# A change to a kernel

A Trainium2 kernel in raw Bass. Each change is traced through the code before it is run; then its result is given, and at the end why.

## The inputs

From the reference program:

~~~python
D_MODEL = 1024
BATCH = 1
SEQ = 256
DEPTH = 1
GRID_W = 64
CTX_LEN = 256
N_MIXERS = 4
N_MOD = 6
EPS = 1e-6
FFN_HIDDEN = -(-8 * D_MODEL // (3 * 256)) * 256
GLA_HEADS = 4
GLA_QK = D_MODEL // 2
GLA_VD = D_MODEL
GLA_DK = GLA_QK // GLA_HEADS
GLA_DV = GLA_VD // GLA_HEADS
GLA_RANK = 16
GLA_GATE_NORM = 16.0
GLA_CHUNK = 64
GLA_IN = 2 * GLA_QK + GLA_VD + D_MODEL + 2 * GLA_RANK
HY_SHORT = 3
HY_BANDS = 16
HY_EMB = 1 + 2 * HY_BANDS
HY_FILTER_DIM = 64
HY_DECAY_TARGET = 1e-2
HY_FAST_DECAY = 0.3
HY_SLOW_DECAY = 1.5
ML_HEADS = 4
ML_INNER = 2 * D_MODEL
ML_DH = ML_INNER // ML_HEADS
ML_BLOCK = 4
ML_NBLOCKS = ML_INNER // ML_BLOCK
ML_CONV = 3
ML_CHUNK = 64
S5_GROUP = 16
S5_GROUPS = D_MODEL // S5_GROUP
S5_STATE = 64
S5_DT_MIN = 1e-3
S5_DT_MAX = 1e-1
N_GLA = (DEPTH + 3) // N_MIXERS
N_HY = (DEPTH + 2) // N_MIXERS
N_ML = (DEPTH + 1) // N_MIXERS
N_S5 = DEPTH // N_MIXERS
DEPTH_2 = 2
HEAD_DIM = 64
ROPE_THETA = 10000.0
RMS_EPS = 1e-6
QBLK = 128
NEG_INF = -1e30
def setup_inputs(seed=0):
    out = dict(first_inputs(seed))
    for name, value in second_inputs(seed + 1).items():
        if name != "x":
            out[name + "_2"] = value
    return out
def setup_inputs(seed=0):
    import zlib
    import numpy as np
    out = dict(_drawn_inputs(seed))
    spreads = {}
    factors = {'gla_norm_g': 5.087, 'ev_q_norm_2': 7.09, 'ev_kv_norm_2': 3.753}
    for name, (base, spread) in spreads.items():
        noise = np.random.default_rng([zlib.crc32(name.encode()), seed]).standard_normal(out[name].shape)
        drawn = base * np.exp(spread * noise) if base else spread * noise
        out[name] = jnp.asarray(drawn.astype(out[name].dtype))
    for name, factor in factors.items():
        out[name] = (out[name] * factor).astype(out[name].dtype)
    return out
~~~

## The kernel

This version passes the check below. Parts that the changes do not touch are left out, as marked.

~~~python
from contextlib import ExitStack
import numpy as np
import concourse.bass as bass
from concourse import mybir
ACT = mybir.ActivationFunctionType
ALU = mybir.AluOpType
F32 = mybir.dt.float32
F32R = mybir.dt.float32r
BF16 = mybir.dt.bfloat16
U32 = mybir.dt.uint32
AX = mybir.AxisListType.X
P = 128
SEQ = 256
NT = SEQ // P
D = 1024
KD = D // P
# ... lines 17 to 21 left out
FF = 2816
FFC = FF // P
# ... lines 24 to 26 left out
NA_H, MLA_H, OD_H = 8, 8, 16
# ... lines 28 to 80 left out
def program(nc, a, out):
    with ExitStack() as ctx:
        def sb(name, shape, dt=F32):
            return ctx.enter_context(nc.sbuf_tensor(name, shape, dt))
        def sem(name):
            return ctx.enter_context(nc.semaphore(name))
        bank = [ctx.enter_context(nc.psum_tensor(f"bank{i}", [P, 512], F32)) for i in range(8)]
# ... lines 88 to 91 left out
        def over(name, where, at, words):
            return nc.alloc_sbuf_tensor_at(name, [P, words], F32R, offset=areas[where] + 4 * at)
        pool = area("weight_pool", POOL)
        work = area("work", 21504)
# ... lines 96 to 117 left out
        def view(t, at, *dims):
            n = 1
            for d in dims:
                n *= d
            v = t[:, at:at + n]
            if len(dims) == 2:
                return v.rearrange("p (a b) -> p a b", b=dims[1])
            if len(dims) == 3:
                return v.rearrange("p (a b c) -> p a b c", b=dims[1], c=dims[2])
            if len(dims) == 4:
                return v.rearrange("p (a b c d) -> p a b c d", b=dims[1], c=dims[2], d=dims[3])
            return v
        def dilated(v):
            return v.rearrange("p (a m s) -> p s m a", m=4, s=4)
        def by_sma(v):
            return v.rearrange("p (s m a) -> p s m a", m=4, s=4)
# ... lines 134 to 137 left out
        gla_high = [over(f"gla_w{j}_high", "weight_pool", 14336 + SLOT * j, SLOT) for j in range(2)]
        gla_low = [over(f"gla_slot{j}_low", "weight_pool", SLOT * j, SLOT) for j in range(SLOTS)]
        G1 = view(work, 0, 2, GH, 512)
        G2 = view(work, 4096, 2, GH, 512)
        qd = view(work, 8192, 2, GH, SEQ)
        kd = view(work, 10240, 2, GH, SEQ)
# ... lines 144 to 147 left out
        qT = view(work, 14336, GH, SEQ)
        vG = view(work, 15360, 4, GLA_V)
        rG = view(work, 19456, NT, D)
        keT = view(hTs, 0, 2, GH, 4, P)
        reset = work[:, 19200:21504]
# ... lines 153 to 159 stand in the diff
            return work[:, 4096 + at:4608 + at] if i < 4 else xn[:, 0, at:at + 512] if i < 8 else hTs[:, at:at + 512]
        def slice_bank(i, turned):
            return bank[(0 if 4 <= i < 8 else 4) + 2 * turned + i % 2]
        def slice_weights(i, k):
            if i == 10:
                return view(work, 16384, KD, 512)[:, k, :]
            return pv(L["mod", i, k // 4])[:, k % 4, :]
        hT = view(hTs, 0, KD, SEQ)
        normT = view(work, 16384, KD, SEQ)
        act_a = view(work, 16384, 2, 512)
        act_s = view(work, 19456, 2, 512)
        hT2 = [view(over(f"hT_{w}", "hT", 2048 * i, 2048), 0, KD, SEQ) for i, w in enumerate(("high", "low"))]
        mid2 = [view(over(f"hidden_{w}", "work", 17408 + 1024 * i, 1024), 0, 2, 512) for i, w in enumerate(("high", "low"))]
        ffU = [[over(f"ffn_up{j}_{w}", "work", at + 2048 * i, 2048) for i, w in enumerate(("high", "low"))]
               for j, at in enumerate((10240, 0))]
        ffD = [[over(f"ffn_down{j}_{w}", "work", at + 4096 + 1024 * i, 1024) for i, w in enumerate(("high", "low"))]
               for j, at in enumerate((10240, 0))]
        mlU = [[over(f"mlp_up{j}_{w}", "work", 8192 * j + 2048 * i, 2048) for i, w in enumerate(("high", "low"))] for j in range(2)]
        mlD = [[over(f"mlp_down{j}_{w}", "work", 8192 * j + 4096 + 2048 * i, 2048) for i, w in enumerate(("high", "low"))]
               for j in range(2)]
        odW = [[over(f"od_w{j}_{w}", where, at + 3072 * i, 3072) for i, w in enumerate(("high", "low"))]
               for j, (where, at) in enumerate((("weight_pool", 9216), ("work", 6656)))]
        evC = [[over(f"ev_c{i}_{w}", where, at + step * i, 1664) for w, where, at, step in (("high", "work", 8192, 2048), ("low", "weight_pool", 12288, 1664))]
# ... lines 183 to 185 left out
        evW = [[over(f"ev_w{i}_high", "work" if i < 5 else "normed", hi, SLOT), over(f"ev_w{i}_low", "weight_pool", lo, SLOT)] for i, (lo, hi) in enumerate(EV_CHUNKS)]
        nabias = view(work, 0, NA_H, NT, SEQ)
        qkN = view(work, 4096, 8, SEQ)
        vN = view(work, 6144, NT, NA_H * HD)
        vM = view(work, 7168, NT, MLA_H * HD)
        qM = view(work, 8192, MLA_H, SEQ)
        kM = view(work, 10240, MLA_H, SEQ)
# ... lines 193 to 207 left out
        odT = view(work, 12800, KD, SEQ)
        frow = consts[:, C_OM:C_OM + D]
        na_mask = view(consts, C_NM, NT, SEQ)
# ... lines 211 to 213 left out
        place = view(consts, C_PM, NT, SEQ)
        gmask = consts[:, C_GM:C_GM + 2 * P].bitcast(U32).rearrange("p (z i) -> p z i", z=2)
        names = """c_loaded vecs_loaded consts_loaded x_loaded ctx_loaded small_loaded gain_loaded gate_w_loaded table_copied bias_loaded final_loaded stored
            pool_zeroed zero_ready silc_zeroed dve_init vec_ps vec_cols silu_done mod_rows mod_loaded mod_copied mod_turned mod_cols eff_ready
# ... lines 218 to 224 stand in the diff
            mk_ps mk_out mv_ps mv_out mq_ps mq_rot mqT_ps mqT_out bias_ready
            s_ps max_ready prob_ready prob_scaled pT_ps pT_ready pv_ps o_out
            od_ps od_raw od_v rot_ready qkT_ps qkT_out out_ready
            w_used out_used act_chain dve_chain""".split()
        s = {n: sem(n) for n in names}
        class Load:
            pass
        loads, landed = [], {}
        def plan(key, at, parts, free, ring=None):
            e = Load()
            size = sum(int(np.prod(sh)) for _, sh, _ in parts)
# ... lines 236 to 245 stand in the diff
                    e.after[b.free[0]] = max(b.free[1], e.after.get(b.free[0], 0))
            loads.append(e)
            return e
        def pv(e, i=0):
            off, sh, _ = e.parts[i]
            return view(pool, e.at + off, *sh)
# ... lines 252 to 264 left out
        L = {}
# ... lines 266 to 273 left out
        def ring_weights(c):
# ... lines 275 to 277 left out
            if len(key) == 2:
                ring_chunk(key, (KD, 256), gin[:, :, col + 256 * i:col + 256 * i + 256], GLA_USED[c])
# ... lines 280 to 288 left out
        for i in (8, 9):
            for half in range(2):
                L["mod", i, half] = plan(f"mod{i}_{half}", 4096 * (i - 8) + 2048 * half,
                                         [(0, (4, 512), mod_v[:, 4 * half:4 * half + 4, i, :])], ("mod_rows", i + 1),
                                         ring=f"w_ring{2 * (i - 8) + half}")
# ... lines 294 to 299 stand in the diff
            if f == 2:
                for half in range(2):
                    L["mod", 11, half] = plan(f"mod11_{half}", 8192 + 2048 * half,
                                              [(0, (4, 512), mod_v[:, 4 * half:4 * half + 4, 11, :])], ("mod_rows", 12),
                                              ring=f"w_ring{(4, 0)[half]}")
            L["ffn"].append(plan(f"ffn{f % FF_RING}", FB * (f % FF_RING),
                                 [(0, (KD, P), fin[:, :, 0, f, :]), (1024, (KD, P), fin[:, :, 1, f, :]),
                                  (2048, (D,), fout[:, f, :])], ("loD_ready", f + 1), ring=f"w_ffn{f % FF_RING}"))
        L["c"] = plan("ev_c", 12288, [(0, (KD, 416), evin[:, :, 1536:1952])], ("c_ps", 2), ring="w_ring0")
        for i in range(4):
            L["qk", i] = plan(f"ev_qk{i}", (15616, 0, 2048, 4096)[i], [(0, (KD, 256), evin[:, :, 256 * i:256 * i + 256])], ("qk_ps", 2 * i + 2), ring=f"w_ring{i + 1}")
        L["va"] = plan("ev_v", 6144, [(0, (KD, 512), evin[:, :, 1024:1536])], ("vn_ps", 2), ring="w_ffn0")
        L["ukv"] = plan("ev_ukv", 10240, [(0, (1, 1024), ukv)], ("mv_ps", 2), ring="w_ffn1")
        L["uq"] = plan("ev_uq", 11264, [(0, (2, 768), uq)], ("mq_ps", 4), ring="w_ffn2")
# ... lines 314 to 357 left out
        U_OD = NA_H + MLA_H
        @block.sync
        def _(sp):
            def fetch(e):
                for name, value in e.after.items():
                    sp.wait_ge(s[name], value)
                for off, sh, src in e.parts:
                    sp.dma_start(view(pool, e.at + off, *sh), src).then_inc(e.sem, 16)
            def fetch_ring(bundles, ring, parts_of, first=0):
# ... lines 367 to 369 left out
                with sp.Fori(0, rounds - 1) as i:
                    for j in range(ring):
                        e = bundles[j]
                        sp.wait_ge(s[e.free[0]], i * ring + e.free[1])
                        for (off, sh, _), src in zip(e.parts, parts_of(i + 1, j)):
                            sp.dma_start(view(pool, e.at + off, *sh), src).then_inc(e.sem, 16)
# ... lines 376 to 391 left out
            sp.dma_start(view(work, 16384, KD, 512), mod_v[:, :, 10, :]).then_inc(s["mod_loaded"], 16)
# ... lines 393 to 409 left out
        def _(g):
# ... lines 411 to 421 left out
            def gate_rows(n):
                g.wait_ge(s["eff_ready"], 3 + 2 * n)
                g.dma_start(gates[n].rearrange("(k p) -> p k", p=P), eff[:, 3 + n, :], allow_slow_non_contiguous=True).then_inc(s["rows_out"], 16)
                g.wait_ge(s["rows_out"], 16 * n + 16)
                g.dma_start(rows[:, n, :], gates[n].partition_broadcast(P)).then_inc(s["rows_in"], 16)
            g.wait_ge(s["gain_loaded"], 16)
            g.wait_ge(s["silu_r"], 4)
            for t in range(NT):
# ... lines 430 to 435 stand in the diff
            gate_rows(1)
            g.wait_ge(s["w_used"], FFC)
            for t in range(NT):
# ... lines 439 to 448 left out
            g.wait_ge(s["o_out"], 8 + OD_PAIRS)
            g.dma_start(frow, a["norm_final_2"].partition_broadcast(P)).then_inc(s["final_loaded"], 16)
        @block.scalar
        def _(act):
# ... lines 453 to 469 left out
            def mod_copy(i):
# ... lines 471 to 473 left out
                act.activation(slice_rows(i), slice_bank(i, 0)[:, :], ACT.Copy).then_inc(s["mod_copied"], 1)
            def norm_stats(n, src, ready, count, before=None):
# ... lines 476 to 478 left out
                for t in range(NT):
# ... lines 480 to 482 left out
                    act.activation(stat[:, at + 2:at + 3], stat[:, at:at + 1], ACT.Sqrt, bias=eps, scale=1.0 / D).then_inc(s["std_ready"], 1)
# ... lines 484 to 497 left out
            def raw_square(n, t, count):
                act.wait_ge(s["res_ready"], count)
                at = NS + 6 * n + t
                act.activation(work[:, 20480:20480 + D], res[:, t, :], ACT.Square, accum_out=stat[:, at:at + 1]).then_inc(s["mean_ready"], 1)
# ... lines 502 to 509 left out
            def high(dst, e, off, landed_at, done):
                act.wait_ge(e.sem, landed_at)
                act.activation(dst[:, :], pool[:, e.at + off:e.at + off + dst.shape[1]], ACT.Copy).then_inc(s[done], 1)
# ... lines 513 to 520 left out
            def gla_split_high(c):
                e = L[GLA_CHUNKS[c]]
                act.wait_ge(e.sem, e.value)
                if c >= 2:
                    act.wait_ge(s[GLA_USED[c - 2][0]], GLA_USED[c - 2][1])
                act.activation(gla_high[c % 2][:, :], pool[:, e.at:e.at + SLOT], ACT.Copy).then_inc(s["gla_hi"], 1)
# ... lines 527 to 576 left out
                   .then_inc(s["silu_r"], 1)
            for zh in range(1, 8, 2):
                act.wait_ge(s["keT_ps"], zh + 1)
# ... lines 580 to 585 stand in the diff
            for t in range(NT):
                act.wait_ge(s["o_sum"], 2 * t + 2)
                act.activation(stat[:, 24 + 4 * t:28 + 4 * t], stat[:, 16 + 4 * t:20 + 4 * t], ACT.Sqrt, bias=eps, scale=1.0 / GDV)\
# ... lines 589 to 601 stand in the diff
            high(ffD[0][0], ffn[0], 2048, ffn[0].value, "hiD_ready")
            def y_stats(n, t):
                act.wait_ge(*((s["y_half"], n + 1) if t == 0 else y_done(n)))
                for b in (2 * t, 2 * t + 1):
                    act.activation(work[:, 20480 + 512 * (b % 2):20992 + 512 * (b % 2)], bank[b][:, :], ACT.Square,
                                   accum_out=stat[:, 32 + b:33 + b]).then_inc(s["y_square"], 1)
                act.wait_ge(s["y_square"], 4 * n + 2 * t + 2)
                chain(act.activation(stat[:, 36 + t:37 + t], stat[:, 33 + 2 * t:34 + 2 * t], ACT.Identity, bias=eps, scale=1.0 / D))
                act.activation(stat[:, 38 + t:39 + t], stat[:, 32 + 2 * t:33 + 2 * t], ACT.Sqrt, bias=stat[:, 36 + t:37 + t], scale=1.0 / D)\
                   .then_inc(s["y_std"], 1)
# ... lines 612 to 619 left out
            act.wait_ge(s["out_used"], 2)
            high(ffU[1][0], ffn[1], 0, ffn[1].value, "hiU_ready")
            def ffn_step(f, j, n_up, n_down, landed_at):
                act.wait_ge(s["ff_ps"], f + 1)
# ... lines 624 to 626 left out
                if n_up:
                    e = ffn[(j + 2) % FF_RING]
                    high(ffU[j % 2][0], e, 0, landed_at + STEP_F * ((j + 2) // FF_RING), "hiU_ready")
                if n_down:
# ... lines 631 to 633 left out
                    high(ffD[(j + 1) % 2][0], e, 2048, landed_at + STEP_F * ((j + 1) // FF_RING), "hiD_ready")
            STEP_F = 16 * 3
            for f in range(FF_RING):
                ffn_step(f, f, True, True, STEP_F)
            with act.Fori(0, FF_LOOPS - 1) as i:
                for j in range(FF_RING):
                    ffn_step(i * FF_RING + (FF_RING + j), j, True, True, i * STEP_F + 2 * STEP_F)
            for f in range(FF_LOOPS * FF_RING, FFC):
                ffn_step(f, f % FF_RING, f + 2 < FFC, f + 1 < FFC, (FF_LOOPS + 1) * STEP_F)
                if f >= FFC - 3 and f < FFC - 1:
                    half = f - (FFC - 3)
                    if half:
                        act.wait_ge(s["ff_ps"], FFC - 1)
                    high(evC[half][0], L["c"], 1664 * half, L["c"].value, "ev_hi")
            act.activation(stat[:, 92:93], eps, ACT.Sqrt)
            for t in range(NT):
                y_stats(1, t)
            raw_square(3, 0, 3)
            raw_high(3, lambda k: vecB[:, VB_MIX + k:VB_MIX + k + 1])
            raw_square(3, 1, 4)
            act.activation(stat[:, NS + 20:NS + 22], stat[:, NS + 18:NS + 20], ACT.Sqrt, bias=eps, scale=1.0 / D).then_inc(s["std_ready"], 1)
            def ev_high(i):
# ... lines 656 to 658 left out
                high(evW[i][0], e, SLOT * max(i - 4, 0), e.value, "ev_hi")
# ... lines 660 to 681 left out
            for t in range(NT):
                act.wait_ge(s["mv_ps"], t + 1)
                act.activation(vM[:, t, :], bank[2 + t][:, :], ACT.Copy).then_inc(s["mv_out"], 1)
            act.activation(stat[:, 92:93], eps, ACT.Exp)
            def exp_unit(u, j, halves, scale, col):
# ... lines 687 to 694 left out
                ins.then_inc(s["prob_ready"], 1)
            def turned_unit(u, j, free):
# ... lines 697 to 699 left out
                act.activation(probT[:, j % 2, :], bank[5 + j % 2][:, :], ACT.Copy).then_inc(s["pT_ready"], 1)
            def ev_exp(u):
# ... lines 702 to 709 left out
                ins.then_inc(s["prob_ready"], 1)
            def ev_turned(u):
# ... lines 712 to 714 left out
                act.activation(evT[:, u % 4, :], bank[5 + u % 2][:, :], ACT.Copy).then_inc(s["pT_ready"], 1)
            for q in range(U_OD // 2 + 1):
# ... lines 717 to 721 left out
                if q == 0:
                    act.wait_ge(s["vn_ps"], 2)
                    act.activation(vN[:, 1, :], bank[7][:, :], ACT.Copy, scale=stat[:, NS + 23:NS + 24]).then_inc(s["vn_act"], 1)
# ... lines 725 to 729 left out
            act.wait_ge(s["o_out"], 8)
# ... lines 731 to 734 left out
            def mlp(l):
                first, per = L["mlp", l], 16 * 2
                def step(r, j, n_up, n_down):
                    st = r * MLP_RING + (FFC + 16 * l + j)
                    act.wait_ge(s["ff_ps"], st + 1)
# ... lines 740 to 762 left out
            act.activation(stat[:, NS + 32:NS + 34], stat[:, NS + 30:NS + 32], ACT.Sqrt, bias=eps, scale=1.0 / D).then_inc(s["std_ready"], 1)
            def od_values(m, par, g, t):
# ... lines 765 to 769 left out
                act.activation(raw[:, t, :], bank[t][:, 0:256], ACT.Copy, scale=stat[:, 93 + t:94 + t]).then_inc(s["od_raw"], 1)
                act.activation(vO[:, par, g, t, :], bank[t][:, 256:384], ACT.Copy, scale=stat[:, 93 + t:94 + t]).then_inc(s["od_v"], 1)
            def od_turned(m, par, g):
                act.wait_ge(s["qkT_ps"], 3 * m + (g + 1))
                act.activation(qkT[:, par, g, :], bank[2][:, :], ACT.Copy).then_inc(s["qkT_out"], 1)
            def od_col(par, j):
                return lambda _: rsum[:, 32 + 4 * par + j:33 + 4 * par + j]
            def od_pair(m, n, pm, pn):
                u = None if n is None else 4 * n + U_OD
                if m is not None:
                    od_high(m, pm, 1, ("w_used", FFC + 16) if isinstance(m, int) and m == 0 else ("od_ps", 6 * m))
                    if n is None:
                        act.activation(stat[:, 92:93], eps, ACT.Exp)
                        act.wait_ge(s["place_ps"], 1)
                        act.activation(stat[:, 93:95], bank[3][:, 0:2], ACT.Copy).then_inc(s["place_ready"], 1)
# ... lines 785 to 828 left out
        def _(dve):
# ... lines 830 to 868 left out
            def low(dst, whole, high, done):
                dve.tensor_tensor(dst, whole, high.bitcast(F32), ALU.subtract).then_inc(s[done], 1)
# ... lines 871 to 938 left out
            def gate_to_ends(z):
# ... lines 940 to 942 left out
                dve.tensor_tensor(G1[:, z, :, 0:256], ends[:, :, whole:whole + 1].to_broadcast([P, GH, 256]),
                                  G2[:, z, :, 0:256], ALU.subtract).then_inc(s["d_ready"], 1)
                dve.tensor_tensor(lat_chunks(G1[:, z]), ends[:, :, 4:8].unsqueeze(3).to_broadcast([P, GH, 4, CHUNK]),
                                  lat_chunks(G2[:, z]), ALU.subtract).then_inc(s["d_ready"], 1)
# ... lines 947 to 1004 left out
            for z in range(2):
                for u in range(2):
                    dve.wait_ge(s["sT_ps"], 2 * z + u + 1)
# ... lines 1008 to 1014 left out
            for j in range(4):
                for z in range(2):
                    dve.wait_ge(s["upd_ps"], 2 * j + z + 1)
# ... lines 1018 to 1045 left out
                                                   in0=bank[2 * t + h // 2][:, GDV * (h % 2):GDV * (h % 2) + GDV],
                                                   scalar=stat[:, 8 + 4 * t + h:9 + 4 * t + h],
                                                   in1=rG[:, t, GDV * h:GDV * h + GDV], op0=ALU.mult, op1=ALU.mult)
                ins.then_inc(s["og_ready"], 1)
# ... lines 1050 to 1062 stand in the diff
            def gated(n, t):
                if t == 0:
                    dve.wait_ge(s["rows_in"], 16 * n + 16)
                for h in range(2):
                    dve.wait_ge(s["y_square"], 4 * n + 2 * t + h + 1)
                    dve.tensor_tensor(xn[:, t, 512 * h:512 * h + 512], bank[2 * t + h][:, :], rows[:, n, 512 * h:512 * h + 512], ALU.mult)\
                       .then_inc(s["y_gated"], 1)
            def gated_update(n, t):
                dve.wait_ge(s["y_std"], 2 * n + t + 1)
                chain(dve.reciprocal(stat[:, 86 + t:87 + t], stat[:, 38 + t:39 + t]))
                dve.wait_ge(s["y_gated"], 4 * n + 2 * t + 2)
                dve.scalar_tensor_tensor(out=res[:, t, :], in0=xn[:, t, :], scalar=stat[:, 86 + t:87 + t], in1=res[:, t, :],
                                         op0=ALU.mult, op1=ALU.add).then_inc(s["res_ready"], 1)
                dve.wait_ge(s["res_ready"], 2 * n + t + 1)
# ... lines 1077 to 1105 left out
                chain.enter(i, 2 * FF_RING)
                for j in range(FF_RING):
                    ffn_step(i * FF_RING + (FF_RING + j), j, True, True)
            chain.leave(FF_LOOPS - 1)
            for f in range(FF_LOOPS * FF_RING, FFC):
                ffn_step(f, f % FF_RING, f + 2 < FFC, f + 1 < FFC)
                if f >= FFC - 3 and f < FFC - 1:
                    half = f - (FFC - 3)
                    low_weights(evC[half], L["c"], 1664 * half, "ev_hi", half + 1, "ev_lo")
            def raw_low(n, gain):
                for i, b in enumerate(RAW_ORDER):
                    dve.wait_ge(s["hT_hi"], RAW_HI[n] + i + 1)
                    for k in (2 * b, 2 * b + 1):
                        src = turned_bank(n, b)[:, 256 * (k - 2 * b):256 * (k - 2 * b) + 256]
                        ins = dve.scalar_tensor_tensor(out=hT2[1][:, k, :], in0=src, scalar=gain(k),
                                                       in1=hT2[0][:, k, :].bitcast(F32), op0=ALU.mult, op1=ALU.subtract)
# ... lines 1122 to 1181 left out
            for t in range(NT):
                for hf in range(2):
# ... lines 1184 to 1186 left out
                    dst = qtm[:, t, 4 * hf:4 * hf + 4, :]
                    dve.tensor_copy(dst[:, :, 0:NOPE], src[:, :, 0:NOPE]).then_inc(s["mq_rot"], 1)
                    rotate(dst[:, :, NOPE:MQ], src[:, :, NOPE:MQ], mrope[:, t], 4, ROPE, rt, lambda ins: ins.then_inc(s["mq_rot"], 1))
# ... lines 1190 to 1197 left out
            def neg_max(u, j, src, halves, scale, addend):
                dve.wait_ge(s["s_ps"], u + 1)
                v = bank[3 + j % 2][:, :].rearrange("p (a k) -> p a k", a=halves)
                dst = stat[:, 48 + 2 * (j % 4):48 + 2 * (j % 4) + halves]
                if addend is not None:
                    if not isinstance(u, int) or u >= 2:
                        dve.wait_ge(s["prob_ready"], u - 1)
                    sc = score[:, j % 2, :].rearrange("p (a k) -> p a k", a=halves)
                    chain(dve.scalar_tensor_tensor(out=sc, in0=v, scalar=scale, in1=addend, op0=ALU.mult, op1=ALU.add))
                    dve.tensor_reduce(dst, sc, AX, ALU.max, negate=True).then_inc(s["max_ready"], 1)
                else:
                    chain(dve.tensor_reduce(dst, v, AX, ALU.max, negate=True))
                    dve.tensor_scalar(dst, dst, scale, None, ALU.mult).then_inc(s["max_ready"], 1)
            def ev_max(u):
                dve.wait_ge(s["s_ps"], u + 1)
                v = bank[EV_SCORE[u % 4]][:, :].rearrange("p (a k) -> p a k", a=2)
                dst = stat[:, 48 + 2 * (u % 4):50 + 2 * (u % 4)]
                if u < MLA_H:
                    chain(dve.tensor_reduce(dst, v, AX, ALU.max, negate=True))
                    dve.tensor_scalar(dst, dst, MQ ** -0.5, None, ALU.mult).then_inc(s["max_ready"], 1)
                    return
                dve.wait_ge(s["bias_ready"], NA_H)
                dve.wait_ge(s["prob_ready"], u - 1)
                sc = score[:, u % 2, :].rearrange("p (a k) -> p a k", a=2)
                chain(dve.scalar_tensor_tensor(out=sc, in0=v, scalar=HD ** -0.5, in1=nabias[:, u - MLA_H], op0=ALU.mult, op1=ALU.add))
                dve.tensor_reduce(dst, sc, AX, ALU.max, negate=True).then_inc(s["max_ready"], 1)
            def ev_scale(u):
                dve.wait_ge(s["prob_ready"], u + 1)
# ... lines 1226 to 1230 left out
            def ev_out(p):
                dve.wait_ge(s["pv_ps"], p + 1)
                dve.tensor_copy(oT[:, (p + 4) % 8, :], bank[EV_OUT[p % 2]][:, 0:SEQ]).then_inc(s["o_out"], 1)
# ... lines 1234 to 1249 left out
            def update(n, t):
                dve.wait_ge(*((s["y_half"], n + 1) if t == 0 else y_done(n)))
# ... lines 1252 to 1259 left out
                ins.then_inc(s["res_ready"], 1)
                dve.wait_ge(s["res_ready"], 2 * n + t + 1)
# ... lines 1262 to 1308 left out
            def od_scale(u, par, j):
                dve.wait_ge(s["prob_ready"], u + 1)
# ... lines 1311 to 1314 left out
            def od_out(n):
                dve.wait_ge(s["pv_ps"], 2 * n + (PV0 + 2))
                dve.tensor_copy(dilated(odT[:, n, :]), by_sma(bank[7][:, 0:SEQ])).then_inc(s["o_out"], 1)
# ... lines 1318 to 1360 left out
        def _(pe):
            mm = pe.matmul
            def landed_wait(e):
                pe.wait_ge(e.sem, e.value)
# ... lines 1365 to 1378 left out
            def turn_raw(n, order=None):
                for t in range(NT):
                    pe.wait_ge(s["res_ready"], 2 * (n - 2) + t + 1)
# ... lines 1382 to 1391 left out
            def mod_slice(i):
                if i >= 2:
                    pe.wait_ge(s["mod_copied"], i - 1)
                for k in range(KD):
                    if i == 10:
                        pe.wait_ge(s["mod_loaded"], 16)
                    elif k % 4 == 0:
                        landed_wait(L["mod", i, k // 4])
# ... lines 1400 to 1433 left out
            for zh in range(8):
                if zh >= 4:
                    pe.wait_ge(s["gate_in"], zh - 3)
                mm(bank[zh % 4][:, :], wgate[:, P * zh:P * zh + P], glrT, start=True, stop=True).then_inc(s["gate_ps"], 1)
# ... lines 1438 to 1442 left out
            def gla_part(w, j, k0, kn, tokens, weights):
                for k in range(k0, k0 + kn):
                    pair = [x[:, k, tokens] for x in gla_tokens], [x[:, k - k0, weights] for x in w]
# ... lines 1446 to 1490 left out
            for z in range(2):
                for u in range(2):
# ... lines 1493 to 1497 left out
                    ins.then_inc(s["sT_ps"], 1)
# ... lines 1499 to 1510 left out
            def context_state(z):
# ... lines 1512 to 1515 left out
                ins.then_inc(s["upd_ps"], 1)
            def state_updates(j):
                pe.wait_ge(s["state_ready"], 2 * j)
                for h in range(GH):
                    for z in range(2):
# ... lines 1521 to 1524 left out
                        if h == GH - 1:
                            ins.then_inc(s["upd_ps"], 1)
# ... lines 1527 to 1536 left out
            def in_chunk(h, banks):
                for b in banks:
                    for z in range(2):
                        ins = mm(bank[b][:, GDV * h:GDV * h + GDV], sT[:, z, b % 2, 2 * h + b // 2, :],
                                 vG[:, 2 + b // 2, GDV * (2 * (b % 2) + h):GDV * (2 * (b % 2) + h) + GDV], start=(h == 0 and z == 0), stop=False,
                                 skip_group_check=True)
# ... lines 1543 to 1556 left out
            def turn_mixed(n, src, ready=None):
                for t in range(NT):
                    if ready:
                        pe.wait_ge(s[ready], t + 1)
                    for b in range(4):
                        for k in (2 * b, 2 * b + 1):
                            ins = pe.transpose(bank[4 + b][:, 256 * (k - 2 * b) + P * t:256 * (k - 2 * b) + P * t + P],
# ... lines 1564 to 1601 stand in the diff
            mod_turn(11)
            pe.wait_ge(s["mod_cols"], 12)
            turn_tokens(2, xn)
            def zero_banks():
# ... lines 1606 to 1618 stand in the diff
                    pe.wait_ge(s["ff_mid"], f - 1)
                for g in range(2):
                    for n, k in enumerate(K_ORDER):
                        if n % 2 == 0 and g == 0:
                            pe.wait_ge(s["hT_lo"], n // 2 + 1)
                        ins = split_mm(bank[4 + j % 2][:, 256 * g:256 * g + 256],
                                       both(ffU[j % 2], lambda x: x[:, 1024 * g + P * k:1024 * g + P * k + P]),
                                       both(hT2, lambda x: x[:, k, :]), n == 0, n == KD - 1)
                ins.then_inc(s["ff_ps"], 1)
            def ffn_down(f, j, last=False):
                pe.wait_ge(s["ff_mid"], f + 1)
                pe.wait_ge(s["loD_ready"], f + 1)
                for b in range(4):
                    ins = split_mm(bank[b][:, :], both(mid2, lambda x: x[:, j % 2, P * (b // 2):P * (b // 2) + P]),
                                   both(ffD[j % 2], lambda x: x[:, 512 * (b % 2):512 * (b % 2) + 512]), False, last, running=True)
                    if last and b == 1:
                        ins.then_inc(s["y_half"], 1)
# ... lines 1636 to 1697 left out
            def latent_keys():
                pe.wait_ge(s["cT_dve"], 1)
                pe.wait_ge(s["qk_dve"], 4)
                landed_wait(L["ukv"])
# ... lines 1702 to 1705 left out
            def latent_queries():
                landed_wait(L["uq"])
# ... lines 1708 to 1725 left out
            def latent_values():
                pe.wait_ge(s["mk_out"], MLA_H)
                for t in range(NT):
                    mm(bank[2 + t][:, :], cT[:, 2, P * t:P * t + P], wk[:, :, NOPE:], start=True, stop=True).then_inc(s["mv_ps"], 1)
# ... lines 1730 to 1743 left out
            def ev_scores(p):
                if p >= 2:
                    pe.wait_ge(s["prob_ready"], 2 * p - 2)
# ... lines 1747 to 1764 left out
            def ev_attend(p):
                pe.wait_ge(s["pT_ready"], 2 * p + 2)
                if p >= 2:
                    pe.wait_ge(s["o_out"], p - 1)
# ... lines 1769 to 1782 left out
            def ev_out(t, k0, kn):
                for k in range(k0, k0 + kn):
                    e = L["eo", k // 4]
                    landed_wait(e)
                    pe.wait_ge(s["o_out"], (k + 4) % 8 + 1)
# ... lines 1788 to 1791 left out
            for q in range(1, U_OD // 2 + 1):
# ... lines 1793 to 1795 left out
                if q == U_OD // 2 - 1:
                    pe.wait_ge(s["prob_ready"], U_OD - 2)
# ... lines 1798 to 1810 left out
            pe.wait_ge(s["o_out"], 7)
            ev_out(1, 4, 4).then_inc(s["out_used"], 1)
            ev_out(0, 2, 2).then_inc(s["y_half"], 1)
            ev_out(1, 0, 4).then_inc(s["out_used"], 1)
            def mlp(l):
                def up(st, j):
# ... lines 1817 to 1825 left out
                    ins.then_inc(s["ff_ps"], 1)
                def down(st, j, last=False):
                    pe.wait_ge(s["ff_mid"], st + 1)
                    pe.wait_ge(s["loD_ready"], st + 1)
                    for t in range(NT):
# ... lines 1831 to 1834 left out
                        if last and t == 0:
                            ins.then_inc(s["y_half"], 1)
# ... lines 1837 to 1878 left out
            def od_scores(u, par, t):
                pe.wait_ge(s["prob_ready"], u)
# ... lines 1881 to 1893 left out
            def od_attend(u, par, t, n):
                pe.wait_ge(s["pT_ready"], u + 2)
                if t == 0:
                    pe.wait_ge(s["o_out"], n + 8)
# ... lines 1898 to 1903 left out
            def od_out(t, k0, kn):
                for k in range(k0, k0 + kn):
                    e = L["oo", k // 4]
                    if t == 0 and k % 4 == 0:
                        landed_wait(e)
                    pe.wait_ge(s["o_out"], 8 + k + 1)
# ... lines 1910 to 1913 left out
            def od_last(n, pn):
# ... lines 1915 to 1932 left out
                pe.wait_ge(s["pT_ready"], U_OD + 4 * OD_PAIRS)
                od_out(1, 0, 4).then_inc(s["out_used"], 1)
                od_out(0, 7, 1).then_inc(s["y_half"], 1)
                od_out(1, 4, 4).then_inc(s["out_used"], 1)
# ... lines 1937 to 1999 left out
~~~

## The check

Each version is built for the chip and then run in the instruction-level simulator with its race detector on. The run must end, and the outputs must be finite and agree with the reference within bounds. A version can fail by a data race, a semaphore race, a deadlock, NaN or inf, wrong values, a read of memory that it has not written, or a refusal by the build. The simulator fills memory that was never written with NaN and refuses most reads of bytes that still belong to an earlier tile.

## Change 1, to the kernel above

~~~diff
--- before.py
+++ after.py
@@ -153,7 +153,10 @@
         states = view(work, 4096, 2, 2, GH, GDV)
         og = view(work, 0, NT, D)
         oT = view(hTs, 2048, KD, SEQ)
-        ogT = view(work, 2048, KD, SEQ)
+        ogT2 = [view(over(f"mixed_{w}", "work", at, 2048), 0, KD, SEQ) for w, at in (("high", 2048), ("low", 12288))]
+        GO_HIGH = [("weight_pool", 16384), ("weight_pool", 17408), ("work", 10240), ("work", 11264), ("work", 14336), ("hT", 1024), ("hT", 2048), ("hT", 3072)]
+        goH = [over(f"gla_out{k}_high", where, at, D) for k, (where, at) in enumerate(GO_HIGH)]
+        goL = [over(f"gla_out{k}_low", "weight_pool", 8192 + D * k, D) for k in range(KD)]
         rows = view(work, 6144, 2, D)
         def slice_rows(i):
             at = 512 * (i % 2)
@@ -218,7 +221,7 @@
             std_ready mean_ready root_ready row_ps row_out ev_hi ev_lo place_ps place_ready xn_ready xT_ps hT_act hT_dve
             glr_ps glr_ready gate_ps gate_in gate_ln gate_sum exp_b decay_ready d_ready exp_d kd_ready ke_ready
             gla_hT_hi gla_hT_lo gla_hi gla_lo half_used proj_ps proj_out silu_r gr_ready keT_ps keT_act keT_dve sT_ps sT_ready upd_ps state_ready inter_ps o_ps o_sq o_sum o_std og_ready
-            ogT_ps ogT_act ogT_dve rows_out rows_in y_half y_square y_gated y_std res_ready
+            go_hi go_lo go_lo_dve ogT_ps ogT_hi ogT_lo rows_out rows_in y_half y_square y_gated y_std res_ready
             hiU_ready loU_ready hiD_ready loD_ready od_hi od_lo hT_hi hT_lo
             ff_ps ff_act ff_mid
             c_ps c_std c_ready cT_ps cT_act cT_dve kpe_ready qk_ps qk_dve vn_ps vn_act vn_dve
@@ -236,10 +239,11 @@
             assert at + size <= POOL, key
             e.at, e.size, e.parts, e.free = at, size, parts, free
             name = ring or f"w_{key}"
-            if name not in landed:
-                landed[name] = [sem(name), 0]
-            landed[name][1] += 16 * len(parts)
-            e.sem, e.value = landed[name][0], landed[name][1]
+            if parts[0][2] is not None:
+                if name not in landed:
+                    landed[name] = [sem(name), 0]
+                landed[name][1] += 16 * len(parts)
+                e.sem, e.value = landed[name][0], landed[name][1]
             e.after = {}
             for b in loads:
                 if b.at < at + size and at < b.at + b.size:
@@ -294,6 +298,7 @@
         plan("gla_split", 10240, [(0, (8192,), None)], ("proj_ps", 20))
         for i in range(2):
             L["go", i] = plan(f"gla_out{i}", [8192, 12288][i], [(0, (4, D), gout[:, 4 * i:4 * i + 4, :])], ("out_used", i + 1))
+        plan("gla_out_high", 16384, [(0, (2048,), None)], ("out_used", 2))
         FB = 3072
         L["ffn"] = []
         for f in range(FFC):
@@ -430,6 +435,11 @@
                 for h in range(GH):
                     v = rG[:, t, GDV * h:GDV * h + GDV]
                     g.tensor_tensor(v, v, gnrow[:, :], ALU.mult).then_inc(s["gr_ready"], 1)
+            for k in range(6):
+                g.wait_ge(s["go_hi"], k + 1)
+                e = L["go", k // 4]
+                g.tensor_tensor(goL[k][:, :], pool[:, e.at + D * (k % 4):e.at + D * (k % 4) + D], goH[k][:, :].bitcast(F32), ALU.subtract)\
+                 .then_inc(s["go_lo"], 1)
             g.wait_ge(s["table_copied"], 16)
             g.wait_ge(s["o_ps"], 1)
             gate_rows(0)
@@ -580,6 +590,14 @@
                 act.activation(keT[:, zh // GH, zh % GH], bank[zh % 4][:, :].rearrange("p (t d) -> p t d", t=4), ACT.Copy)\
                    .then_inc(s["keT_act"], 1)
             act.activation(stat[:, 92:93], eps, ACT.Sqrt)
+            def gla_out_high(k):
+                high(goH[k], L["go", k // 4], D * (k % 4), L["go", k // 4].value, "go_hi")
+            act.wait_ge(s["sT_ps"], 4)
+            for k in range(5):
+                gla_out_high(k)
+            act.wait_ge(s["upd_ps"], 8)
+            for k in range(5, KD):
+                gla_out_high(k)
             act.wait_ge(s["o_ps"], 1)
             for b in range(4):
                 act.activation(work[:, 12288 + 512 * b:12800 + 512 * b], bank[b][:, :], ACT.Square).then_inc(s["o_sq"], 1)
@@ -589,13 +607,9 @@
                    .then_inc(s["o_std"], 1)
             mod_copy(8)
             mod_copy(9)
-            def turn_evac(n, dst, order):
-                for b in (0, 2):
-                    act.wait_ge(s["ogT_ps"], 4 * n + b + 1)
-                    for k in (2 * b, 2 * b + 1):
-                        ins = act.activation(order(dst[:, k, :]), by_sma(bank[4 + b][:, 256 * (k - 2 * b):256 * (k - 2 * b) + 256]), ACT.Copy)
-                    ins.then_inc(s["ogT_act"], 1)
-            turn_evac(0, ogT, by_sma)
+            for b in range(4):
+                act.wait_ge(s["ogT_ps"], b + 1)
+                act.activation(ogT2[0][:, 2 * b:2 * b + 2, :], bank[4 + b][:, :].rearrange("p (k t) -> p k t", k=2), ACT.Copy).then_inc(s["ogT_hi"], 1)
             ffn = L["ffn"]
             act.wait_ge(s["og_ready"], 2)
             high(ffU[0][0], ffn[0], 0, ffn[0].value, "hiU_ready")
@@ -1050,13 +1064,13 @@
             mod_reduce(8)
             mod_reduce(9)
             dve.wait_ge(s["mod_cols"], 10)
-            def turn_evac(n, dst, order):
-                for b in (1, 3):
-                    dve.wait_ge(s["ogT_ps"], 4 * n + b + 1)
-                    for k in (2 * b, 2 * b + 1):
-                        ins = dve.tensor_copy(order(dst[:, k, :]), by_sma(bank[4 + b][:, 256 * (k - 2 * b):256 * (k - 2 * b) + 256]))
-                    ins.then_inc(s["ogT_dve"], 1)
-            turn_evac(0, ogT, by_sma)
+            for k in (6, 7):
+                dve.wait_ge(s["go_hi"], k + 1)
+                e = L["go", 1]
+                low(goL[k][:, :], pool[:, e.at + D * (k - 4):e.at + D * (k - 4) + D], goH[k][:, :], "go_lo_dve")
+            for b in range(4):
+                dve.wait_ge(s["ogT_hi"], b + 1)
+                low(ogT2[1][:, 2 * b:2 * b + 2, :], bank[4 + b][:, :].rearrange("p (k t) -> p k t", k=2), ogT2[0][:, 2 * b:2 * b + 2, :], "ogT_lo")
             ffn = L["ffn"]
             low_weights(ffU[0], ffn[0], 0, "hiU_ready", 1, "loU_ready")
             low_weights(ffD[0], ffn[0], 2048, "hiD_ready", 1, "loD_ready")
@@ -1564,38 +1578,36 @@
                                                src[:, t, P * k:P * k + P], ident)
                         if t == NT - 1:
                             ins.then_inc(s["ogT_ps"], 1)
-            def out_product(n, keys, srcT, order=(0, 1)):
-                def part(e, i, b, kk):
-                    k = 4 * order[i] + kk
-                    return mm(bank[b][:, :], srcT[:, k, P * (b // 2):P * (b // 2) + P], pv(e)[:, kk, 512 * (b % 2):512 * (b % 2) + 512],
-                              start=(i == 0 and kk == 0), stop=(i == 1 and kk == 3))
-                if n:
-                    pe.wait_ge(s["prob_ready"], U_OD)
-                    pe.wait_ge(s["o_out"], 7)
-                else:
-                    pe.wait_ge(s["ogT_act"], 2)
-                    pe.wait_ge(s["ogT_dve"], 2)
-                e = L[keys[order[0]]]
-                landed_wait(e)
-                for kk in range(4):
-                    for b in range(4):
-                        ins = part(e, 0, b, kk)
-                ins.then_inc(s["out_used"], 1)
-                e = L[keys[order[1]]]
-                landed_wait(e)
-                if n:
-                    pe.wait_ge(s["o_out"], 8)
-                for b in range(4):
-                    for kk in range(4):
-                        ins = part(e, 1, b, kk)
-                    if b == 1:
-                        ins.then_inc(s["y_half"], 1)
-                ins.then_inc(s["out_used"], 1)
+            def split_mm(out_, left, right, start, stop, running=False):
+                flag = {"skip_group_check": True} if running or not (start or stop) else {}
+                mm(out_, left[0], right[0], start=start, stop=False, **flag)
+                mm(out_, left[0], right[1], start=False, stop=False, **flag)
+                return mm(out_, left[1], right[0], start=False, stop=stop, **flag)
+            def both(pair, pick):
+                return [pick(x) for x in pair]
             mod_turn(8)
             mod_turn(9)
             pe.wait_ge(s["mod_cols"], 10)
             turn_mixed(0, og, "og_ready")
-            out_product(0, [("go", 0), ("go", 1)], ogT)
+            def out_part(k, b):
+                t, h = b // 2, b % 2
+                return split_mm(bank[b][:, :], both(ogT2, lambda x: x[:, k, P * t:P * t + P]),
+                                both((goH[k], goL[k]), lambda x: x[:, 512 * h:512 * h + 512]), k == 0, k == KD - 1)
+            for k in range(4):
+                pe.wait_ge(s["ogT_lo"], k // 2 + 1)
+                pe.wait_ge(s["go_lo"], k + 1)
+                for b in range(4):
+                    ins = out_part(k, b)
+            ins.then_inc(s["out_used"], 1)
+            pe.wait_ge(s["ogT_lo"], 4)
+            pe.wait_ge(s["go_lo"], 6)
+            pe.wait_ge(s["go_lo_dve"], 2)
+            for b in range(4):
+                for k in range(4, KD):
+                    ins = out_part(k, b)
+                if b == 1:
+                    ins.then_inc(s["y_half"], 1)
+            ins.then_inc(s["out_used"], 1)
             mod_slice(10)
             mod_slice(11)
             mod_turn(10)
@@ -1606,13 +1618,6 @@
                 for b in range(4):
                     mm(bank[b][:, :], zero[:, 0:P], zero[:, :], start=True, stop=False, skip_group_check=True)
             zero_banks()
-            def split_mm(out_, left, right, start, stop, running=False):
-                flag = {"skip_group_check": True} if running or not (start or stop) else {}
-                mm(out_, left[0], right[0], start=start, stop=False, **flag)
-                mm(out_, left[0], right[1], start=False, stop=False, **flag)
-                return mm(out_, left[1], right[0], start=False, stop=stop, **flag)
-            def both(pair, pick):
-                return [pick(x) for x in pair]
             def ffn_up(f, j):
                 pe.wait_ge(s["loU_ready"], f + 1)
                 if not isinstance(f, int) or f >= 2:
~~~

### Trace

1. The diff, hunk by hunk.
- Layout: `ogT` becomes `ogT2`, high at work 2048..4096 and low at work 12288..14336. `goH` takes eight 1024-word homes. `goL[k]` sits at pool 8192+1024k.
- Semaphores: `go_hi go_lo go_lo_dve ogT_hi ogT_lo` are added; `ogT_act ogT_dve` go.
- `plan`: a load whose source is None gets no semaphore.
- A placeholder `gla_out_high` is planned at pool 16384..18432, freed at `out_used` 2.
- GpSimd: low parts for k=0..5.
- ScalarE: high parts of the eight weight rows after `sT_ps` 4 and `upd_ps` 8; the `ogT2` highs.
- VectorE: low parts for k=6,7, then the `ogT2` lows.
- TensorE: `out_product` becomes split matmuls; `split_mm` and `both` move up.

2. Does an in-place low part lose its source? `L["go",0]` is at 8192 and `L["go",1]` at 12288, each with four rows of 1024. For k=0 the source is 8192 and `goL[0]` is 8192; for k=5 the source is 12288+1024=13312 and `goL[5]` is 13312; for k=7, 15360 both. Each is one elementwise subtraction onto its own input at equal addresses. ScalarE read the same row first, and `go_hi` k+1 counts that read. ScalarE's `high` waited for `e.sem`, so the DMA precedes as well. This closes.

3. Who held the `goH` homes before? Pool 16384..18432 is the second `gla_high` slot (14336+2048, with SLOT = 8·256 = 2048 words), read by the projections. Work 10240..12288 is `kd`, 14336..15360 is `qT`. The first five writes follow `act.wait_ge(s["sT_ps"], 4)`, the last score product, which stands behind the projections and the consumption of `kd` on TensorE. The skill's TensorE page states that matmuls start and complete in program order, so those reads are done. Rows 5..7 go to hT 1024..4096, inside `keT` (2·4·4·128 = 4096 words), after `upd_ps` 8. `context_state` gives 2 and the later `state_updates` 2 each, matching the VectorE wait whose top value is 2·3+1+1=8. `mod_copy(8)` and `(9)` write hT 0..512 and 512..1024 through `slice_rows`, just below row 5. Nothing collides here on the printed lines.

4. Is the `ogT2` low half free when VectorE writes it? ScalarE's Square scratch is work 12288..14336. Those squares finished before `ogT_hi`, because ScalarE is strict FIFO and the `o_sum` and `og_ready` chain ran between. The VectorE write waits for `ogT_hi` b+1. Its source is bank 4+b, which ScalarE has finished reading by that count; ScalarE may by then read bank 5+b, another bank. Closed.

5. Counts for TensorE. k=0: `ogT_lo` 1, `go_lo` 1; k=3: `ogT_lo` 2, `go_lo` 4. Second half: `ogT_lo` 4, `go_lo` 6, `go_lo_dve` 2. GpSimd gives exactly 6, VectorE 2 and 4. Start flag at k==0, stop at k==7; bank b holds one group of its own. `out_used` reaches 1 and then 2, `y_half` 1. No cycle: GpSimd waits on `go_hi` 6, which needs `upd_ps` 8 and the landing of `L["go",1]`, ahead of the output stage. The counts are reachable.

6. Who writes the new buffers again, and when? The FFN buffers share `work`. `ffU` with at=10240 puts `ffU[0][0]` at 10240..12288 and `ffU[0][1]` at 12288..14336. `ffD[0][0]` is 10240+4096 = 14336..15360. So `ffU[0][0]` is exactly `goH[2]` and `goH[3]`, `ffU[0][1]` is exactly the `ogT2` low half, and `ffD[0][0]` is exactly `goH[4]`. Does anything hold those writes until the output product has read them?

ScalarE's sequence after the change is four `ogT_hi` activations, then
`act.wait_ge(s["og_ready"], 2)` and
`high(ffU[0][0], ffn[0], 0, ffn[0].value, "hiU_ready")`, then
`high(ffD[0][0], ffn[0], 2048, ffn[0].value, "hiD_ready")`.
`og_ready` 2 was already met before the transposes that raise `ogT_ps`. The other wait is `e.sem` of `ffn[0]`.

7. Could the landing of `ffn[0]` imply that the product is finished? It lies at pool 0..3072. The overlapping earlier loads printed are the halves of mod 8 (4096·0 and +2048), free at `mod_rows` 9; the output loads start at 8192 and 12288 and `gla_out_high` at 16384. Its `after` therefore gets no `out_used` from them. Mod 8 rows are consumed before `mod_copy(8)`, ahead of `turn_mixed`. The sync engine's fetch order is left out. Even with a fetch that needs `out_used` 1 in front (the mod 11 halves at 8192, planned only at f==2), that value covers rows 0..3 only and leaves row 4 and the `ogT2` low half open. The printed `act.wait_ge(s["out_used"], 2)` comes only later, before `high(ffU[1][0], ...)`.

8. The collision by hand. After `ogT_hi` reaches 4, ScalarE may write work 10240..12288 at once. TensorE at that point may still need `ogT_lo`, produced by VectorE after `ogT_hi`, before it reads `goH[2]` in `out_part(2, b)` and `goH[3]` in `out_part(3, b)`. No semaphore runs from those matmuls to the ScalarE write. The same holds for `ffD[0][0]` against `out_part(4, b)`. On VectorE, `low_weights(ffU[0], ffn[0], 0, "hiU_ready", ...)` writes 12288..14336 right after the `ogT_lo` subtractions, gated by `hiU_ready`, while TensorE reads the `ogT2` low half until k=7. In the former code `ogT` ended at work 4096 and the weights stayed in the pool, so `og_ready` was enough; now it is not.

9. The rest, briefly. `ffU[1]` at work 0..4096 overlaps the `ogT2` high half but waits for `out_used` 2. `ffn[4]` and `ffn[5]` in the pool inherit `out_used` 2 through the plans, and `ffn[2]`, `ffn[3]` inherit `out_used` 1, which matches the reads of rows 0..3. hT 1024..4096 is rewritten only after the transposes that follow the product on TensorE.

10. Forecast: the unordered write of `ffU[0][0]` over `goH[2]` and `goH[3]`, with the companion overwrites of `goH[4]` and the `ogT2` low half, should be reported by the race detector before any value is compared. Wrong values would be the consequence, met later. The remaining doubt is the unprinted fetch order.

Verdict before the run: it fails with a data race (chance of passing: 5 in 100).

### Result

The version read memory that it had not written, or went out of bounds.

~~~text
RuntimeError: Attempt to read data for sbuf tensor mixed_low_59 (id: 35) accessed memory that's potentially conflicting with
  - ffn_up0_low_81 (line 93, 
~~~

## Trying a fix

Steps 6 and 8 found this: `mixed_low` is the `ogT2` low half at work 12288..14336, and `ffn_up0_low` is `ffU[0][1]` at the same words. VectorE overwrites it before TensorE's reads. The cut message leaves out the rest of the conflict list.

~~~diff
--- before.py
+++ after.py
@@ -612,5 +612,5 @@
                 act.activation(ogT2[0][:, 2 * b:2 * b + 2, :], bank[4 + b][:, :].rearrange("p (k t) -> p k t", k=2), ACT.Copy).then_inc(s["ogT_hi"], 1)
             ffn = L["ffn"]
-            act.wait_ge(s["og_ready"], 2)
+            act.wait_ge(s["out_used"], 2)
             high(ffU[0][0], ffn[0], 0, ffn[0].value, "hiU_ready")
             high(ffD[0][0], ffn[0], 2048, ffn[0].value, "hiD_ready")
~~~

`out_used` 2 follows the last split product, so ScalarE cannot overwrite `goH[2]`, `goH[3]` or `goH[4]` early. VectorE's low half waits for `hiU_ready`, which now follows that count. `og_ready` 2 is implied through the transposes. The product needs no later ScalarE work, so no printed cycle appears. The remaining risk is an unprinted user of a new buffer home or a numerical difference hidden by the first error. Chance of passing: 85 in 100.

The patched version passed the check.

The run confirms that the order bought by `out_used` 2 cures the conflict; the patched version was not run on a chip. VectorE follows through `hiU_ready`. It gives up overlap of the `ffU[0]` and `ffD[0]` splits with the product. For `ffU[0][0]` alone, `out_used` 1 would cover `goH[2]` and `goH[3]`, but `hiU_ready` would then no longer hold VectorE's write over the `ogT2` low half, which would need its own wait for `out_used` 2; no run tested that finer split.

## Why change 1 failed

The check's text says that the simulator refuses most reads of bytes that still belong to an earlier tile. The message shows a refusal of a read of `mixed_low` that conflicts with `ffn_up0_low`, a later buffer over the same bytes. Before the change, `ogT` at work 2048..4096 lay under `ffU[1]`, whose writes stand behind `act.wait_ge(s["out_used"], 2)`. Four of the new homes, the `ogT2` low half and `goH[2]` to `goH[4]`, lie under `ffU[0]` and `ffD[0][0]`, which had no such wait. A chip could be harmed: the Trainium skill's big-picture page calls unsynchronised access to one memory a real hazard.

The trace in hindsight. Steps 6 to 8 reached the cause, including that VectorE's `low_weights` "writes 12288..14336 right after the `ogT_lo` subtractions". Step 10 went wrong: "should be reported by the race detector before any value is compared", with `goH[2]` and `goH[3]` placed first.

It assumed that a missing order always shows as a race. It did not apply the check's own line that the simulator "refuses most reads of bytes that still belong to an earlier tile". `over` gives the two buffers different names over equal bytes, so a read under the old name after a write under the new one meets that refusal. Here the new owner is the later buffer, which the forecast did not consider.

The refused read was not of a `goH` row; which pair comes first depends on timing that the page does not print.

Step 3 stated that `kd` was consumed before `sT_ps` 4, and took the reads of `qT` as done by then too; the printed lines do not show that. The `goH` overlaps with `ffU[0][0]` and `ffD[0][0]` of step 8 remain in the patched version, now ordered by `out_used` 2.

To carry over. When a change gives new named buffers bytes that a later stage's buffers also cover, find the wait, or the chain of waits, that holds each later write until the last read under the old name. If none exists, expect this simulator possibly to refuse the stale-name read rather than report a race.
